# A change to a kernel

A Trainium2 kernel in raw Bass. Each change is traced through the code before it is run; then its result is given, and at the end why.

## The inputs

From the reference program:

~~~python
D_MODEL = 1024
BATCH = 1
SEQ = 512
DEPTH = 2
D_ATTN = 512
ATTN_HEADS = 4
ATTN_QK_DIM = 64
ATTN_V_DIM = 128
Q_BLOCK = 128
REL_BUCKETS = 32
REL_MAX_DISTANCE = 128
SUBLN_EPS = 1e-5
D_HYENA = 512
HYENA_ORDER = 2
HYENA_SHORT_CONV = 3
N_DIRS = 2
FILTER_BANDS = 16
FILTER_EMB = 2 * FILTER_BANDS + 1
FILTER_WIDTH = 64
FAST_DECAY_PCT = 0.3
SLOW_DECAY_PCT = 1.5
DECAY_TARGET = 1e-2
NORM_EPS = 1e-6
FILTER_CH = N_DIRS * HYENA_ORDER * D_HYENA
W_IN_COLS = 4 * D_ATTN + 4 * D_HYENA + 2 * D_MODEL
GDN_HEADS = 4
GDN_DK = 128
GDN_DV = 128
GDN_CHUNK = 64
CONV_K = 4
MLA_HEADS = 8
MLA_Q_LORA = 384
MLA_KV_LORA = 256
MLA_NOPE = 128
MLA_ROPE = 64
MLA_DV = 128
ROPE_THETA = 10000.0
LRU_WIDTH = 512
LRU_BLOCKS = 8
LRU_BW = LRU_WIDTH // LRU_BLOCKS
RG_C = 8.0
RMS_EPS = 1e-6
L2_EPS = 1e-6
GDN_WIDTH = GDN_HEADS * GDN_DV
MLA_WIDTH = MLA_HEADS * MLA_DV
MIX_WIDTH = GDN_WIDTH + MLA_WIDTH + LRU_WIDTH
MLA_QK = MLA_NOPE + MLA_ROPE
IN_WIDTH = sum(IN_SPLITS)
def setup_inputs(seed=0):
    out = dict(first_inputs(seed))
    for name, value in second_inputs(seed + 1).items():
        if name != "x":
            out[name + "_2"] = value
    return out
def setup_inputs(seed=0):
    import zlib
    import numpy as np
    out = dict(_drawn_inputs(seed))
    spreads = {}
    factors = {'conv_b': 6.359,
     'flt_b1': 3.507,
     'flt_b2': 2.712,
     'flt_freq': 8.0,
     'norm_gain_2': 8.0,
     'gdn_out_norm_2': 8.0,
     'mla_q_norm_2': 8.0,
     'mla_kv_norm_2': 8.0,
     'lru_conv_b_2': 4.9,
     'lru_b_r_2': 27.911,
     'lru_b_i_2': 8.0,
     'final_norm_2': 26.775}
    for name, (base, spread) in spreads.items():
        noise = np.random.default_rng([zlib.crc32(name.encode()), seed]).standard_normal(out[name].shape)
        drawn = base * np.exp(spread * noise) if base else spread * noise
        out[name] = __import__('jax').numpy.asarray(drawn.astype(out[name].dtype))
    for name, factor in factors.items():
        out[name] = (out[name] * factor).astype(out[name].dtype)
    return out
~~~

## The kernel

This version passes the check below. Parts that the changes do not touch are left out, as marked.

~~~python
import math
from contextlib import ExitStack
import numpy as np
import concourse.bass as bass
from concourse import mybir
ALU = mybir.AluOpType
ACT = mybir.ActivationFunctionType
AX = mybir.AxisListType
F32 = mybir.dt.float32
F32R = mybir.dt.float32r
P = 128
S = 512
D = 1024
KT = D // P
NT = S // P
DEPTH = 2
NCONST = 5
H = 4
# ... lines 19 to 22 left out
BUCKETS = 32
# ... lines 24 to 30 left out
MH = 8
QL, KVL = 384, 256
# ... lines 33 to 45 left out
SPLIT = ("u", "q", "k", "v", "za", "zh", "gh", "ga", "lx", "gc", "gba", "lz", "mq", "mkv", "gz", "mz",
# ... lines 47 to 53 left out
        n += k
    return at, n
COL_A, NCOL_A = columns([("pre", 8), ("post", 8), ("subln", 1), ("cw", 36), ("cb", 12), ("fb", 8)])
COL_B, NCOL_B = columns([("norm", 8), ("gw", 48), ("gout", 1), ("qn", 3), ("kvn", 2), ("lw", 16), ("lb", 4),
                         ("br", 4), ("bi", 4), ("ap", 4), ("fin", 8)])
CON, NCON = columns([("ident", P), ("incl", P), ("lvl", len(LEVELS) * P), ("neg", P), ("cos", S), ("sin", S),
                     ("t", NT)])
FILTER_OF = (1, 0)
FILTERS_AFTER = {5: (0, (0, 1)), 6: (0, (2, 3)), 9: (1, (0, 1)), 10: (1, (2, 3))}
SPECTRUM_AFTER = 8
BESIDE_HYENA = {
    (0, "ut"): [("q", 0)], (0, "us"): [("q", j) for j in range(1, 4)] + [("k", j) for j in range(4)] + [("v", 0)],
# ... lines 66 to 80 stand in the diff
        return [(kind, l, o, n) for n in range(8)]
    for l in range(DEPTH):
        jobs += [("ss", f"A{l}")] if l else []
        for j in range(12):
            jobs += [("mlp", l, j // 2)] if j in (0, 2, 4) else []
            jobs += [("u", l, j)]
            turn, tbs = FILTERS_AFTER.get(j, (0, ()))
            jobs += [("flt", l, turn, tb, d) for tb in tbs for d in range(DIRS)]
            jobs += transform("fs", l, 0) if j == SPECTRUM_AFTER else []
        for o in range(ORDERS):
            jobs += [("ut", l, o, tb) for tb in range(4)] + [(g, l, j) for g, j in BESIDE_HYENA[o, "ut"]]
            jobs += transform("fs", l, 1) if o == 0 else []
            jobs += transform("us", l, o) + [(g, l, j) for g, j in BESIDE_HYENA[o, "us"]]
            jobs += [("iy", l, o, ct) for ct in range(4)]
            jobs += [(g, l, j) for g, j in BESIDE_HYENA[o, "iy"]] if o == 0 else []
        jobs += [("vt", l, j) for j in range(4)] + [("zh", l, j) for j in range(2, 4)]
        todo = [(h, i) for h in range(H) for i in range(NT)]
        for n, (h, i) in enumerate(todo):
            if n == 0:
                jobs += [("s", l, h, i, 0), ("s", l, h, i, 1)]
            if n + 1 < len(todo):
# ... lines 102 to 108 stand in the diff
        jobs += [(g, l, j) for g in ("pa", "wo") for j in range(KT)] + [("ps", l)]
    for l in range(DEPTH):
        jobs += [("ss", f"B{l}")] + [("lx", l, j) for j in range(4)] + [("gc", l, j) for j in range(4)]
        jobs += [("lg", l, j, gate) for j in range(4) for gate in range(2)]
        jobs += [("gc", l, j) for j in range(4, 8)] + [("gba", l)] + [("gc", l, j) for j in range(8, 12)]
        jobs += [("lz", l, j) for j in range(4)] + [("l2", l, 0), ("mq", l, 0), ("l2", l, 1), ("mq", l, 1), ("mq", l, 2)]
        jobs += [("lb", l, j) for j in range(8)] + [("gN", l)]
        jobs += [("gB", l, h, 1) for h in range(H)] + [("mkv", l, 0)]
        jobs += [("gB", l, h, 0) for h in range(H)] + [("mkv", l, 1), ("mkv", l, 2)]
        jobs += [(g, l, tt) for g in ("kk", "qk") for tt in range(NT)]
        jobs += [("qs", l), ("ks", l)] + [("X0", l, tt) for tt in range(NT)]
        for n in range(1, len(LEVELS)):
            jobs += [("P", l, n, tt) for tt in range(NT)] + ([("qr", l, n - 3)] if n >= 3 else [])
            jobs += [(TURN_AT[n], l, tt) for tt in range(NT)] if n in TURN_AT else []
            jobs += [(g, l, n, tt) for tt in range(NT) for g in (("dXT", "dX") if n < len(LEVELS) - 1 else ("dXT",))]
        jobs += [("qr", l, 3)] + [(g, l, tt) for tt in range(NT) for g in ("w", "u_")]
# ... lines 125 to 135 stand in the diff
        jobs += [("mo", l, MH - 1)]
        jobs += [("mz", l, MH - 1)] + [("wo2", l, j) for j in range(KT)]
    return jobs + [("ss", "F")]
def weight_chunks():
    split, direct = [], []
    per = {"pa": 2, "ph": 2, "qr": 2, "qn": 2, "kn": 2, "vv": 2}
    for job in psum_plan():
        g, l, n = job[0], job[1], job[-1]
        if g == "wo2":
            split += [("wo2a", l, m) for m in {0: (0, 1), 1: ()}.get(n, (n,))]
        if g in SPLIT:
            split.append(job)
# ... lines 148 to 150 left out
def load_order():
# ... lines 152 to 154 left out
    todo = [(-9, "layer", 0), (-7, "transforms", 0), (-6, "bias rows", 0)]
# ... lines 156 to 158 left out
    for l in range(DEPTH):
        todo += [(at["flt", l, 0, 3, 1] + 0.3, "filter weights", l), (at["u", l, 9] + 0.3, "park", l),
                 (at["iy", l, 0, 3] + 0.3, "unpark", l),
                 (at["iy", l, 1, 3] + 0.3, "bias", l), (at["os", l, H - 1] + 0.3, "x in", f"A{l}"),
                 (at["ps", l] + 0.3, "x out", f"A{l}"), (at["mo", l, MH - 1] + 0.4, "x in", f"B{l}")]
        if l:
            todo += [(at["os", l - 1, H - 1] + 0.4, "layer", l), (at["wo2", l - 1, KT - 1] + 0.3, "x out", f"B{l - 1}")]
    todo += [(at["ps", DEPTH - 1] + 0.2, "gate blocks", 0), (at["mo", 0, MH - 1] + 0.3, "gate blocks", 1)]
# ... lines 167 to 169 left out
STEPS = {
# ... lines 171 to 175 left out
    "hg": (DEPTH, ORDERS), "yeo": (DEPTH, ORDERS, 4), "z_out": (DEPTH, ORDERS, 4), "zh_used": (DEPTH, 4),
# ... lines 177 to 179 left out
    "l2_inv": (DEPTH, 2), "on_inv": (DEPTH,), "z_silu": (DEPTH, 3), "kr_rot": (DEPTH,), "kr": (DEPTH,), "gc_mid": (DEPTH, 12),
# ... lines 181 to 185 left out
    "kr_hi": (DEPTH,), "kr_lo": (DEPTH,), "qr_hi": (DEPTH, MH), "qr_lo": (DEPTH, MH), "mmax": (DEPTH, MH, NT), "mp": (DEPTH, MH, NT), "mixed": (DEPTH, 12),
}
def program(nc, t):
    ctx = ExitStack()
    with ctx:
# ... lines 191 to 207 left out
        small = sb("small", [P, 64])
# ... lines 209 to 277 left out
        X, XT = view(rb, "X", 4, H, P), view(rb, "XT", 4, H, P)
# ... lines 279 to 289 left out
        qn, kn = view({"qn": rb["lt"]}, "qn", MH, S), view({"kn": rb["XT"]}, "kn", MH, S)
        vn, PT = view({"vn": rb["q"]}, "vn", MH, S), view({"PT": rb["qg"]}, "PT", 2, 4, S)
        ob, pm = view({"ob": rb["Pm"]}, "ob", MH, S), view(rb, "spare", 3, S)
        zm, zg = qn, kn
# ... lines 294 to 307 left out
        qr_parts = typed("qr_parts", rb["Pm"], MH * S).rearrange("p (h s) -> p h s", h=MH)
# ... lines 309 to 321 left out
        EPS6, EPS5, ZERO, EPSL, ONE = (small[:, n:n + 1] for n in range(5))
# ... lines 323 to 353 left out
        def after(name, *index):
            return steps[name], count(name, *index)
# ... lines 356 to 359 left out
        def full(*job):
            return bank_full[PLACE[job][0]], PLACE[job][1]
        def release(*job):
            return bank_read[PLACE[job][0]]
        def read(*job):
            return bank_read[PLACE[job][0]], PLACE[job][1]
        block = ctx.enter_context(nc.Block())
        @block.sync
        def _(sp):
# ... lines 369 to 374 left out
            for kind, n in load_order():
# ... lines 376 to 418 left out
                elif kind == "gate blocks":
                    sp.wait_ge(*(full("mo", n - 1, MH - 1) if n else full("ps", DEPTH - 1)))
                    sp.dma_start(lw[:, :, :, :], t["lru_w"][n]).then_inc(lru_in, 16)
                elif kind == "x in":
# ... lines 423 to 425 left out
                    else:
                        sp.wait_ge(*full("mo", l, MH - 1))
# ... lines 428 to 446 left out
        def _(pe):
# ... lines 448 to 522 left out
            for l in range(DEPTH):
# ... lines 524 to 542 left out
                def tile(g, j):
                    if g in SPLIT:
                        split_tile(g, l, j)
                        return
                    per, kt, src = {"pa": (2, 4, za), "ph": (2, 4, uc)}[g]
                    ps = take(g, l, j)
                    w = direct_w((g, l, j - j % per), kt)
                    for k in range(kt):
                        ins = mm(ps[:, 0:S], w[:, j % per, k, :], src[:, k, :], start=k == 0, stop=k == kt - 1)
                    ins.then_inc(filled(g, l, j), 1)
                def filter_spectrum(o):
                    if l == 0 and o == 0:
                        pe.wait_ge(dft_in, 32)
                    pe.wait_ge(*after("pq1", l, o, 3))
                    for n, sums in enumerate(FS_SUMS):
                        ps = take("fs", l, o, n)
                        for k, (m, pm_, r) in enumerate(sums):
                            ins = mm(ps[:, 0:512], dft[:, m, :], pq[:, pm_, r, :], start=k == 0, stop=k == len(sums) - 1)
                        ins.then_inc(filled("fs", l, o, n), 1)
# ... lines 562 to 567 stand in the diff
                for j in range(12):
                    if j in (2, 4):
                        network(j // 2)
                    if j == 0:
                        split_pair(("u", l, 0), ("u", l, 1), ph)
                    elif j > 1:
                        split_tile("u", l, j)
                    if j == 5:
                        pe.wait_ge(*after("mlp_sb", l, 2))
                    turn, tbs = FILTERS_AFTER.get(j, (0, ()))
                    if 0 in tbs:
                        pe.wait_ge(delta_in, 64 * l + 32 * (turn + 1))
# ... lines 580 to 583 left out
                for o in range(ORDERS):
                    if o:
                        pe.wait_ge(*after("z_out", l, 0, 3))
                    else:
                        for j in range(4):
                            pe.wait_ge(*read("u", l, j))
                    for tb in range(4):
                        ps = take("ut", l, o, tb)
                        for ct in range(4):
                            ins = nc.tensor.transpose(ps[:, ct * P:(ct + 1) * P], uc[:, ct, tb:S:RES], ident)
                        ins.then_inc(filled("ut", l, o, tb), 1)
                    for g, j in BESIDE_HYENA[o, "ut"]:
# ... lines 596 to 602 stand in the diff
                    out = [take("iy", l, o, ct) for ct in range(4)]
                    for r in (0, 2, 1, 3):
                        pe.wait_ge(*after("yeo", l, o, (0, 2, 1, 3).index(r)))
                        for ct in range(4):
                            for part in range(2):
                                ins = mm(out[ct][:, r * P:(r + 1) * P], YEO[:, r, part, ct * P:(ct + 1) * P],
                                         idft[:, r, part, :], start=part == 0, stop=part == 1)
                            if r == RES - 1:
                                ins.then_inc(filled("iy", l, o, ct), 1)
                    if o == 0:
                        for g, j in BESIDE_HYENA[o, "iy"]:
                            tile(g, j)
# ... lines 615 to 632 left out
                    ins.then_inc(filled("wt", l, h, i), 1)
                def values(h):
                    ps = take("o", l, h)
                    pe.wait_ge(*read("wt", l, h, NT - 1))
                    for kb in range(NT):
                        ins = mm(ps[:, 0:S], vA[:, h, kb * P:(kb + 1) * P], WT[:, h % 2, kb, :],
                                 start=kb == 0, stop=kb == NT - 1)
                    ins.then_inc(filled("o", l, h), 1)
                todo = [(h, i) for h in range(H) for i in range(NT)]
                pe.wait_ge(*read("vt", l, H - 1))
                scores(0, 0)
# ... lines 644 to 657 stand in the diff
                        tile("ga", j)
                    column_sums(("os", l, h), [(tmp[:, h % 2, :], ("o_sq", l, h))])
                for j in BEFORE_HEAD_NORM[H]:
                    tile("ga", j)
                pe.wait_ge(*after("ya", l, H - 1))
                for j in range(KT):
                    tile("pa", j)
                for j in range(KT):
                    split_tile("wo", l, j, parts=None if j else f"M{l}")
                column_sums(("ps", l), [(hs["A0"][:, 0, :], ("post_acc", l))])
            for l in range(DEPTH):
# ... lines 669 to 671 left out
                def tile(g, j=None):
                    if g in SPLIT:
                        split_tile(*((g, l) if j is None else (g, l, j)))
                        return
                    per, kt, src = {"qn": (2, 3, cq), "qr": (2, 3, cq), "kn": (2, 2, ckv)}[g]
                    ps = take(g, l, j)
                    w = direct_w((g, l, j - j % per), kt)
                    for k in range(kt):
                        ins = mm(ps[:, 0:S], w[:, j % per, k, :], src[:, k, :], start=k == 0, stop=k == kt - 1)
                    ins.then_inc(filled(g, l, j), 1)
# ... lines 682 to 684 left out
                def values_tile(h):
                    ps = take("vv", l, h)
                    w = direct_w(("vv", l, h - h % 2), 2)
# ... lines 688 to 691 left out
                    ins.then_inc(filled("vv", l, h), 1)
# ... lines 693 to 817 left out
                for ck in range(NC_):
# ... lines 819 to 833 left out
                        ps = take("su", l, ck)
                        for h in range(H):
                            ins = mm(ps[:, h * P:(h + 1) * P], kg[part, tt, h, :], vnew[part, tt % 2, h, :],
                                     start=True, stop=True)
                        ins.then_inc(filled("su", l, ck), 1)
                    for h in range(H):
                        ins = mm(out[:, h * CH:(h + 1) * CH], vnew[part, tt % 2, h, :], dtm[part, tt, h, part],
                                 start=False, stop=h == H - 1)
                    ins.then_inc(filled("oc", l, ck), 1)
                    for g, j in BESIDE_STATE[ck]:
                        if g == "vv":
# ... lines 845 to 863 stand in the diff
                        pe.wait_ge(*after("qr_lo", l, h))
                    turned = qr_parts[:, h, i * P:(i + 1) * P].bitcast(F32R)
                    mm(ps[:, 0:n], turned, kr_parts[:, 0, 0:n].bitcast(F32R), start=False, stop=False)
                    mm(ps[:, 0:n], turned, kr_parts[:, 1 + h % 2, 0:n].bitcast(F32R),
                       start=False, stop=True).then_inc(filled("ms", l, h, i), 1)
                def mturn(h, i):
                    ps = take("mt", l, h, i)
                    pe.wait_ge(*after("mp", l, h, i))
                    for kb in range(i + 1):
                        ins = nc.tensor.transpose(ps[:, kb * P:(kb + 1) * P], pm[:, (NT * h + i) % 3, kb * P:(kb + 1) * P], ident)
                    ins.then_inc(filled("mt", l, h, i), 1)
                def mvalues(h):
                    ps = take("mo", l, h)
                    pe.wait_ge(*read("mt", l, h, NT - 1))
                    for kb in range(NT):
                        ins = mm(ps[:, kb * P:S], vn[:, h, kb * P:(kb + 1) * P], PT[:, h % 2, kb, kb * P:S],
                                 start=kb == 0, stop=kb == NT - 1)
                    ins.then_inc(filled("mo", l, h), 1)
                todo = [(h, i) for h in range(MH) for i in range(NT)]
# ... lines 883 to 888 stand in the diff
                    for g, j in BESIDE_LATENT[n]:
                        tile(g, j)
                    mturn(h, i)
                    if i == 0 and h:
                        mvalues(h - 1)
                mvalues(MH - 1)
                tile("mz", MH - 1)
                own = [(oc_hi[:, j, :], oc_rest[:, j, :], ("oc_hi", l, j), ("oc_rest", l, j)) for j in range(4)] + \
                      [(oa_hi[:, j, :], oa_rest[:, j, :], ("oa_hi", l, j), ("oa_rest", l, j)) for j in range(4)]
                def own_half(j):
                    ps = take("wo2", l, j)
# ... lines 900 to 922 left out
        def _(act):
            a = nc.scalar.activation
            steps_done = [0]
            def link(ins):
                steps_done[0] += 1
                ins.then_inc(act_step, 1)
                act.wait_ge(act_step, steps_done[0])
# ... lines 930 to 953 left out
            def load_roots():
                link(a(small[:, 60:61], small[:, 4:5], ACT.Sqrt))
# ... lines 956 to 980 left out
            for l in range(DEPTH):
# ... lines 982 to 991 left out
                def keep(g, j):
                    dst = {"q": qA, "k": kA, "v": vA, "gh": PH, "ga": PA}[g]
                    await_split(g, l, j)
                    a(dst[:, j, :], bank(g, l, j)[:, 0:S], ACT.Copy, scale=0.125 if g == "q" else 1.0).then_inc(release(g, l, j), 1)
                    act.wait_ge(*read(g, l, j))
# ... lines 997 to 1002 left out
                def decays(turn, tbs):
# ... lines 1004 to 1006 left out
                    for tb in tbs:
# ... lines 1008 to 1011 left out
                        a(fls[tb % 2][:, 0:2, :], delta, ACT.Exp,
# ... lines 1013 to 1037 left out
                a(small[:, 12:14], small[:, 10:12], ACT.Exp).then_inc(up("lam_exp", l), 1)
# ... lines 1039 to 1048 left out
                def beside(g, j):
# ... lines 1050 to 1053 left out
                    else:
                        keep(g, j)
# ... lines 1056 to 1059 left out
                def gate_h(j):
                    await_split("zh", l, j)
                    if j >= 2:
                        act.wait_ge(*after("zh_used", l, j - 2))
                    a(tmp[:, j % 2, :], bank("zh", l, j)[:, 0:S], ACT.Silu).then_inc(release("zh", l, j), 1)
                    act.wait_ge(*read("zh", l, j))
                for o in range(ORDERS):
                    if o == 0:
                        act.wait_ge(*after("pq1", l, 1, 3))
                    for tb in range(4):
                        act.wait_ge(*full("ut", l, o, tb))
                        a(uN[:, tb, :], bank("ut", l, o, tb)[:, :], ACT.Copy).then_inc(release("ut", l, o, tb), 1)
                        act.wait_ge(*read("ut", l, o, tb))
                    for g, j in BESIDE_HYENA[o, "ut"]:
                        beside(g, j)
                    if o == 0:
                        filter_twos(1)
                    signal_twos(o)
                    for g, j in BESIDE_HYENA[o, "us"]:
                        beside(g, j)
                    if o == 0:
                        for g, j in BESIDE_HYENA[o, "iy"]:
                            beside(g, j)
                for h in range(H):
                    act.wait_ge(*full("vt", l, h))
# ... lines 1085 to 1090 stand in the diff
                        act.wait_ge(*after("lmax", l, h, i, cc))
                        a(LG[:, i % 2, cc, :], LG[:, i % 2, cc, :], ACT.Exp,
                                   bias=small[:, 20 + 2 * (i % 2) + cc:21 + 2 * (i % 2) + cc],
                                   accum_out=small[:, 24 + 2 * (i % 2) + cc:25 + 2 * (i % 2) + cc]).then_inc(up("exp", l, h, i, cc), 1)
                        act.wait_ge(*after("exp", l, h, i, cc))
                def keep_w(h, i):
                    act.wait_ge(*full("wt", l, h, i))
                    if i == 0 and h >= 2:
                        act.wait_ge(*full("o", l, h - 2))
                    a(WT[:, h % 2, :, i * P:(i + 1) * P],
                               bank("wt", l, h, i)[:, :].rearrange("p (k q) -> p k q", k=NT), ACT.Copy).then_inc(release("wt", l, h, i), 1)
                    act.wait_ge(*read("wt", l, h, i))
                def keep_values(h):
                    act.wait_ge(*full("o", l, h))
                    a(oA[:, h, :], bank("o", l, h)[:, 0:S], ACT.Copy).then_inc(release("o", l, h), 1)
                    act.wait_ge(*read("o", l, h))
                exps(0, 0)
# ... lines 1108 to 1115 stand in the diff
                        keep_values(h - 1)
                    if n == KT - 1:
# ... lines 1118 to 1124 stand in the diff
                        if sq >= 2:
                            act.wait_ge(*full("os", l, sq - 2))
                        a(tmp[:, sq % 2, :], oA[:, sq, :], ACT.Square).then_inc(up("o_sq", l, sq), 1)
                        act.wait_ge(*after("o_sq", l, sq))
                    for j in BEFORE_HEAD_NORM[h]:
                        keep("ga", j)
                    if h:
                        act.wait_ge(*after("ya", l, h - 1))
                    root(("os", l, h), P, EPS5)
                for j in BEFORE_HEAD_NORM[H]:
                    keep("ga", j)
                for half in range(2):
# ... lines 1137 to 1151 left out
            for l in range(DEPTH):
# ... lines 1153 to 1158 left out
                def keep(job, dst):
                    if job[0] in SPLIT:
                        await_split(*job)
                    else:
                        act.wait_ge(*full(*job))
                    a(dst, bank(*job)[:, 0:S], ACT.Copy).then_inc(release(*job), 1)
                    act.wait_ge(*read(*job))
# ... lines 1166 to 1186 left out
                link(a(small[:, 32:36], colB[:, l, COL_B["ap"]:COL_B["ap"] + 4], ACT.Abs))
                a(small[:, 36:40], small[:, 32:36], ACT.Exp, scale=-1.0).then_inc(up("lru_y", l), 1)
# ... lines 1189 to 1197 left out
                for j in range(4):
                    act.wait_ge(*after("loga", l, j))
                    a(la[:, j, :], lr[:, j, :], ACT.Exp).then_inc(up("la", l, j), 1)
# ... lines 1201 to 1210 left out
                link(a(tmp4[:, 1, :], tmp4[:, 1, :], ACT.Exp, scale=-1.0))
                a(small[0:H, 44:45], heads4[:, l, 0:1], ACT.Exp).then_inc(up("ga_y", l), 1)
# ... lines 1213 to 1238 left out
                keep(("mq", l, 0), cq[:, 0, :])
# ... lines 1240 to 1242 left out
                a(tmp4[:, 0, :], gates[:, 1, :], ACT.Exp).then_inc(up("exp_gc", l), 1)
                a(gates[:, 3, :], tmp4[:, 1, :], ACT.Exp).then_inc(up("exp_rest", l), 1)
                keep(("mq", l, 1), cq[:, 1, :])
                keep(("mq", l, 2), cq[:, 2, :])
                act.wait_ge(*full("gN", l))
                a(gN[:, :], bank("gN", l)[:, 0:64], ACT.Copy).then_inc(release("gN", l), 1)
                for h in range(H):
                    act.wait_ge(*full("gB", l, h, 1))
                    a(qg[:, h, :], bank("gB", l, h, 1)[:, 0:S], ACT.Exp).then_inc(up("egb", l, h), 1)
                keep(("mkv", l, 0), ckv[:, 0, :])
                for tt in range(NT):
                    act.wait_ge(*read("gB", l, H - 1, 1))
                    a(dtm[:, tt, :, :], dtm[:, tt, :, :], ACT.Exp).then_inc(up("dexp", l, tt), 1)
                keep(("mkv", l, 1), ckv[:, 1, :])
# ... lines 1257 to 1289 left out
                for ck in range(NC_):
                    keep(("qn", l, ck), qn[:, ck, :])
# ... lines 1292 to 1295 left out
                    for g, j in BESIDE_STATE[ck]:
                        keep((g, l, j), (kn if g == "kn" else vn)[:, j, :])
                for h in range(H):
                    a(onsq[:, h, :], oa[:, h, :], ACT.Square).then_inc(up("on_sq", l, h), 1)
                def turned_hi(h):
                    own = slice(ROPE * (h % 2), ROPE * (h % 2) + ROPE)
                    a(qr_parts[own, h, :].bitcast(F32R), qr[own, h // 2, :], ACT.Copy).then_inc(up("qr_hi", l, h), 1)
                act.wait_ge(*full("qn", l, MH - 1))
                act.wait_ge(*after("kr", l))
                a(kr_parts[:, 0, :].bitcast(F32R), kr, ACT.Copy).then_inc(up("kr_hi", l), 1)
                act.wait_ge(*after("qr_sb", l, 3))
# ... lines 1307 to 1320 stand in the diff
                    n = (i + 1) * P
                    act.wait_ge(*after("mmax", l, h, i))
                    m = (NT * h + i) % 3
                    a(pm[:, m, 0:n], bank("ms", l, h, i)[:, 0:n], ACT.Exp, scale=msc,
                               bias=small[:, 20 + m:21 + m], accum_out=small[:, 24 + m:25 + m]).then_inc(release("ms", l, h, i), 1)
                    act.wait_ge(*read("ms", l, h, i))
                def mkeep(h, i):
                    act.wait_ge(*full("mt", l, h, i))
                    if i == 0 and h >= 2:
                        act.wait_ge(*full("mo", l, h - 2))
                    a(PT[:, h % 2, 0:i + 1, i * P:(i + 1) * P],
                               bank("mt", l, h, i)[:, 0:(i + 1) * P].rearrange("p (k q) -> p k q", k=i + 1), ACT.Copy).then_inc(release("mt", l, h, i), 1)
                    act.wait_ge(*read("mt", l, h, i))
# ... lines 1334 to 1346 stand in the diff
                    if 8 <= n < 12:
                        act.wait_ge(*after("qr_lo", l, MH - 1))
                        a(oc_hi[:, n - 8, :].bitcast(F32R), oc[:, n - 8, :], ACT.Copy).then_inc(up("oc_hi", l, n - 8), 1)
                act.wait_ge(*read("gz", l, H - 1))
                a(zg[:, 0:4, :], zg[:, 0:4, :], ACT.Silu).then_inc(up("z_silu", l, 0), 1)
                a(zm[:, 0:4, :], zm[:, 0:4, :], ACT.Silu).then_inc(up("z_silu", l, 1), 1)
                act.wait_ge(*full("ms", l, MH - 1, NT - 1))
                for h in range(4):
                    act.wait_ge(*after("mixed", l, h))
                    a(oa_hi[:, h, :].bitcast(F32R), oa[:, h, :], ACT.Copy).then_inc(up("oa_hi", l, h), 1)
                keep_values(MH - 1)
                keep(("mz", l, MH - 1), zm[:, MH - 1, :])
                a(zm[:, 4:8, :], zm[:, 4:8, :], ACT.Silu).then_inc(up("z_silu", l, 2), 1)
# ... lines 1360 to 1363 left out
        def _(dve):
            v = nc.vector
            steps_done = [0]
            def link(ins):
                steps_done[0] += 1
                ins.then_inc(dve_step, 1)
                dve.wait_ge(dve_step, steps_done[0])
# ... lines 1371 to 1373 left out
            for n, val in enumerate((1e-6, 1e-5, 0.0, 1.0, 1.0)):
                link(v.memset(small[:, n:n + 1], val))
# ... lines 1376 to 1412 left out
            for l in range(DEPTH):
# ... lines 1414 to 1417 left out
                for n in range(2):
                    v.tensor_tensor_reduce(tmp[:, n, 0:64], lamv[:, 2 * n, :], lamv[:, 2 * n + 1, :], 1.0, 0.0,
                                                    ALU.mult, ALU.add, small[:, 10 + n:11 + n]).then_inc(up("lam_sums", l, n), 1)
# ... lines 1421 to 1490 left out
                link(v.tensor_tensor(small[:, 14:15], small[:, 12:13], small[:, 13:14], ALU.subtract))
                link(v.tensor_scalar(small[:, 15:16], small[:, 14:15], LAM_INIT[l], None, ALU.add))
                link(v.tensor_scalar(small[:, 16:17], ca("subln"), 1.0 - LAM_INIT[l], None, ALU.mult))
# ... lines 1494 to 1540 left out
                for ct in range(4):
                    dve.wait_ge(*read("zh", l, ct))
                    v.tensor_tensor(uc[:, ct, :], uc[:, ct, :], tmp[:, ct % 2, :], ALU.mult).then_inc(up("zh_used", l, ct), 1)
                    dve.wait_ge(*after("zh_used", l, ct))
                dve.wait_ge(bias_in, 32 + 16 * (l + 1))
                todo = [(h, i) for h in range(H) for i in range(NT)]
                def logits(h, i):
                    for cc in range(2):
# ... lines 1549 to 1551 left out
                        v.tensor_tensor_reduce(LG[:, i % 2, cc, :], bank("s", l, h, i, cc)[:, 0:S],
                                                        biasT[:, h, b0:b0 + S], 1.0, -3.0e38, ALU.add, ALU.max,
                                                        small[:, 17 + cc:18 + cc]).then_inc(release("s", l, h, i, cc), 1)
                        dve.wait_ge(*read("s", l, h, i, cc))
                        v.tensor_scalar(small[:, 20 + n:21 + n], small[:, 17 + cc:18 + cc], -1.0, None,
                                                 ALU.mult).then_inc(up("lmax", l, h, i, cc), 1)
                        dve.wait_ge(*after("lmax", l, h, i, cc))
                def weigh(h, i):
                    dve.wait_ge(*after("exp", l, h, i, 0))
                    dve.wait_ge(*after("exp", l, h, i, 1))
                    n = 24 + 2 * (i % 2)
                    link(v.reciprocal(small[:, 28:30], small[:, n:n + 2]))
                    link(v.tensor_tensor(small[:, 30:31], small[:, 29:30], small[:, 15:16], ALU.mult))
                    link(v.tensor_scalar(LG[:, i % 2, 1, :], LG[:, i % 2, 1, :], small[:, 30:31], None, ALU.mult))
                    if (h, i) >= (0, 2):
                        ph_, pi = todo[todo.index((h, i)) - 2]
                        dve.wait_ge(*full("wt", l, ph_, pi))
                    v.scalar_tensor_tensor(WW[:, i % 2, :], LG[:, i % 2, 0, :], small[:, 28:29],
                                                    LG[:, i % 2, 1, :], ALU.mult, ALU.subtract).then_inc(up("w", l, h, i), 1)
                    dve.wait_ge(*after("w", l, h, i))
                logits(0, 0)
                for n, (h, i) in enumerate(todo):
# ... lines 1574 to 1581 stand in the diff
                for h in range(H):
                    dve.wait_ge(*read("os", l, h))
                    dve.wait_ge(*read("za", l, h))
                    recip()
                    link(v.scalar_tensor_tensor(oA[:, h, :], oA[:, h, :], small[:, 16:17], rs[:, :], ALU.mult,
                                                    ALU.mult))
                    v.tensor_tensor(za[:, h, :], za[:, h, :], oA[:, h, :], ALU.mult).then_inc(up("ya", l, h), 1)
                    dve.wait_ge(*after("ya", l, h))
                for j in range(KT):
                    dve.wait_ge(*full("pa", l, j))
                    dve.wait_ge(*after("ga_sig", l, j // 4))
                    v.tensor_tensor(PA[:, j, :], bank("pa", l, j)[:, 0:S], PA[:, j, :], ALU.mult).then_inc(release("pa", l, j), 1)
# ... lines 1594 to 1618 left out
            for l in range(DEPTH):
# ... lines 1620 to 1647 left out
                log1p_of(small[:, 36:40], small[:, 46:50], small[:, 50:54], small[:, 54:58])
                ap4 = colB[:, l, COL_B["ap"]:COL_B["ap"] + 4]
                link(v.tensor_scalar(small[:, 46:50], ap4, -1.0, 0.0, ALU.mult, ALU.max))
                link(v.tensor_tensor(small[:, 54:58], small[:, 54:58], small[:, 46:50], ALU.add))
                link(v.tensor_scalar(small[:, 54:58], small[:, 54:58], -8.0, None, ALU.mult))
                for j in range(0, 4):
                    conv(j)
                for j in range(4):
                    dve.wait_ge(*read("lg", l, j, 0))
                    v.tensor_scalar(lr[:, j, :], lr[:, j, :], small[:, 54 + j:55 + j], None, ALU.mult).then_inc(up("loga", l, j), 1)
# ... lines 1658 to 1687 left out
                link(v.tensor_scalar(gates[:, 3, :], gates[:, 3, :], small[0:H, 44:45], -1.0, ALU.mult, ALU.mult))
# ... lines 1689 to 1837 left out
                def turned_lo(h):
                    own = slice(ROPE * (h % 2), ROPE * (h % 2) + ROPE)
                    other = slice(ROPE * (1 - h % 2), ROPE * (1 - h % 2) + ROPE)
                    dve.wait_ge(*after("qr_hi", l, h))
                    v.tensor_tensor(qr_parts[other, h, :].bitcast(F32R), qr[own, h // 2, :], qr_parts[own, h, :],
                                    ALU.subtract).then_inc(up("qr_lo", l, h), 1)
                dve.wait_ge(*after("kr_hi", l))
                link(v.memset(kr_parts[:, 1:3, :], 0.0))
                link(v.tensor_tensor(kr_parts[0:ROPE, 1, :].bitcast(F32R), kr[0:ROPE, :], kr_parts[0:ROPE, 0, :], ALU.subtract))
                v.tensor_tensor(kr_parts[ROPE:P, 2, :].bitcast(F32R), kr[ROPE:P, :], kr_parts[ROPE:P, 0, :],
                                ALU.subtract).then_inc(up("kr_lo", l), 1)
                for h in range(6):
                    turned_lo(h)
                dve.wait_ge(*read("on", l))
# ... lines 1852 to 1863 stand in the diff
                    dve.wait_ge(*full("ms", l, h, i))
                    ps = bank("ms", l, h, i)
                    link(v.tensor_tensor(ps[:, i * P:(i + 1) * P], ps[:, i * P:(i + 1) * P], neg, ALU.add))
                    link(v.tensor_reduce(small[:, 17:18], ps[:, 0:(i + 1) * P], AX.X, ALU.max))
                    m = (NT * h + i) % 3
                    v.tensor_scalar(small[:, 20 + m:21 + m], small[:, 17:18], -msc, None, ALU.mult).then_inc(up("mmax", l, h, i), 1)
                    dve.wait_ge(*after("mmax", l, h, i))
                def mweigh(h, i):
                    n = (i + 1) * P
                    dve.wait_ge(*read("ms", l, h, i))
                    m = (NT * h + i) % 3
                    link(v.reciprocal(small[:, 28:29], small[:, 24 + m:25 + m]))
                    v.tensor_scalar(pm[:, m, 0:n], pm[:, m, 0:n], small[:, 28:29], None, ALU.mult).then_inc(up("mp", l, h, i), 1)
                    dve.wait_ge(*after("mp", l, h, i))
                mlogits(*todo[0])
                mlogits(*todo[1])
                for n, (h, i) in enumerate(todo):
# ... lines 1881 to 1886 stand in the diff
                                        ALU.subtract).then_inc(up("oc_rest", l, n - 10), 1)
                for j in range(8):
                    dve.wait_ge(*after("z_silu", l, j // 4))
                    if j < 4:
                        dve.wait_ge(*read("nb", l, j))
                        v.tensor_tensor(oa[:, j, :], oa[:, j, :], zg[:, j, :], ALU.mult).then_inc(up("mixed", l, j), 1)
                    else:
                        dve.wait_ge(*read("mo", l, j - 4))
                        v.tensor_tensor(ob[:, j - 4, :], ob[:, j - 4, :], zm[:, j - 4, :], ALU.mult).then_inc(up("mixed", l, j), 1)
                for j in range(4):
                    dve.wait_ge(*after("oa_hi", l, j))
# ... lines 1898 to 1900 left out
                for j in range(4, MH):
                    dve.wait_ge(*read("mo", l, j))
                    v.tensor_tensor(ob[:, j, :], ob[:, j, :], zm[:, j, :], ALU.mult).then_inc(up("mixed", l, 4 + j), 1)
# ... lines 1904 to 1914 left out
        def _(pool):
# ... lines 1916 to 1930 left out
            for n in range(len(split)):
                for l in range(DEPTH):
                    if n == SPLIT_AT["mz", l, 0] + 2:
# ... lines 1934 to 1946 left out
def buckets():
    rel = np.arange(-(S - 1), S)
    nb = BUCKETS // 2
    exact = nb // 2
    n = np.abs(rel)
    nf = np.maximum(n, 1).astype(np.float32)
    large = exact + (np.log(nf / np.float32(exact)) / np.float32(math.log(128 / exact))
                     * np.float32(nb - exact)).astype(np.int32)
    b = np.where(rel > 0, nb, 0) + np.where(n < exact, n, np.minimum(large, nb - 1))
# ... lines 1956 to 1993 left out
def kernel(**inputs):
# ... lines 1995 to 2004 left out
    cut = dict(zip(("gq", "gk", "gv", "gb", "ga", "gz", "mq", "mkv", "mkr", "mz", "lx", "lz"),
                   np.split(w2, np.cumsum(widths)[:-1], axis=-1)))
    cut["pad"] = np.zeros((DEPTH, D, GATES - 2 * H), np.float32)
    cut["gba"] = np.concatenate([cut["gb"], cut["pad"], cut["ga"]], -1)
    cut["mkv"] = np.concatenate([cut["mkv"], cut["mkr"], cut["mkr"]], -1)
    cut["gc"] = np.concatenate([cut["gq"], cut["gk"], cut["gv"]], -1)
    first = dict(zip(("q", "k", "v", "za", "u", "zh", "ga", "gh"),
                     np.split(x["w_in"], np.cumsum((512, 512, 512, 512, 1536, 512, 1024))[:].tolist(), axis=-1)))
    uq = x["mla_w_uq_2"].reshape(DEPTH, QL, MH, P + ROPE)
    ukv = x["mla_w_ukv_2"].reshape(DEPTH, KVL, MH, 2 * P)
    whole = {**cut, **{g: first[g] for g in ("q", "k", "v", "za", "u", "zh", "gh")}}
    whole["ga_"] = first["ga"]
    whole.update(pa=x["w_pa"], ph=x["w_ph"], wo=x["w_out"], qn=uq[..., :P].reshape(DEPTH, QL, -1),
                 qr=uq[..., P:].reshape(DEPTH, QL, -1), kn=ukv[..., :P].reshape(DEPTH, KVL, -1),
                 vv=ukv[..., P:].reshape(DEPTH, KVL, -1))
    whole["wo2"] = np.concatenate([x["w_out_2"][:, 1536:], x["w_out_2"][:, :1536]], 1)
    def chunk(g, l, n, tiles=1, rows=slice(None)):
        w = whole["ga_" if g == "ga" else g][l][rows, n * P:(n + tiles) * P]
# ... lines 2023 to 2069 left out
~~~

## The check

Each version is built for the chip and then run in the instruction-level simulator with its race detector on. The run must end, and the outputs must be finite and agree with the reference within bounds. A version can fail by a data race, a semaphore race, a deadlock, NaN or inf, wrong values, a read of memory that it has not written, or a refusal by the build. The simulator fills memory that was never written with NaN and refuses most reads of bytes that still belong to an earlier tile. The race detector takes semaphore waits and drains, with what follows from them, as order. Queue order serves between TensorE's matmuls and transposes, except in the row-tile case below; on another engine it does not order a compute instruction's write after an earlier compute instruction's read, whatever the distance. It also counts as data races, when nothing orders them, two engines on one PSUM bank and 32-partition quadrant, reads included; two matmuls from different row tiles of one tiling mode into one bank and quadrant; and two Pool instructions in which different Q7 cores both read or both write the same 16 partitions, the cores being counted from each operand's start partition. A wait on an engine's compute instruction covers its earlier compute instructions. Most reads of SBUF or PSUM bytes last written under another tensor's name are refused, padding included.

## Change 1, to the kernel above

~~~diff
--- before.py
+++ after.py
@@ -66,15 +66,17 @@
     (0, "iy"): [("v", 1)], (1, "ut"): [],
     (1, "us"): [("v", 2), ("v", 3)] + [("za", j) for j in range(4)] + [("zh", 0), ("zh", 1)],
 }
-BESIDE_ATTENTION = [[("gh", n)] if n < KT else [("ph", n - KT)] for n in range(H * NT)]
+BESIDE_ATTENTION = [[("gh", 0), ("gh", 1)]] + [[("gh", n)] for n in range(2, KT)] + [[("ph", n)] for n in range(KT)] + [[("ga", 0)]]
 BESIDE_LATENT = [[] for _ in range(MH * NT)]
 for _h in range(1, MH):
     BESIDE_LATENT[NT * _h] = [("mz", _h - 1)]
 for _h, _n in enumerate((10, 18, 22, 26)):
     BESIDE_LATENT[_n] = [("gz", _h)]
+for _n in range(4):
+    BESIDE_LATENT[_n] = [("kn", 4 + _n)]
 BESIDE_STATE = [[("kn", n)] if n < 4 else [("vv", n - 4)] for n in range(NC_)]
 TURN_AT = {1: "vN", 2: "kN"}
-BEFORE_HEAD_NORM = [(1,), (2,), (3, 4), (5,), (6, 7)]
+BEFORE_HEAD_NORM = [(2,), (3,), (4,), (5,), (6, 7)]
 def psum_plan():
     jobs = [("ss", "A0")] + [("bias", h, half) for h in range(H) for half in range(2)]
     def transform(kind, l, o):
@@ -102,7 +104,7 @@
                 jobs += [("s", l, *todo[n + 1], 0), ("s", l, *todo[n + 1], 1)]
             jobs += [(g, l, j) for g, j in BESIDE_ATTENTION[n]]
             jobs += [("wt", l, h, i)] + ([("o", l, h - 1)] if i == 0 and h else [])
-        jobs += [("ga", l, 0), ("o", l, H - 1)]
+        jobs += [("ga", l, 1), ("o", l, H - 1)]
         for h in range(H):
             jobs += [("ga", l, j) for j in BEFORE_HEAD_NORM[h]] + [("os", l, h)]
         jobs += [("ga", l, j) for j in BEFORE_HEAD_NORM[H]]
@@ -125,11 +127,11 @@
         for ck in range(NC_):
             jobs += [("vn", l, ck), ("qn", l, ck), ("oc", l, ck)] + ([("su", l, ck)] if ck < NC_ - 1 else [])
             jobs += [(g, l, j) for g, j in BESIDE_STATE[ck]]
-        jobs += [("kn", l, h) for h in range(4, MH)] + [("on", l)]
-        jobs += [("vv", l, h) for h in range(4, MH)] + [("nb", l, h) for h in range(H)]
+        jobs += [("on", l)]
+        jobs += [("vv", l, h) for h in range(4, MH)]
         todo = [(h, i) for h in range(MH) for i in range(NT)]
         for n, (h, i) in enumerate(todo):
-            jobs += ([("ms", l, h, i), ("ms", l, *todo[1])] if n == 0 else [])
+            jobs += ([("ms", l, h, i), ("ms", l, *todo[1])] + [("nb", l, j) for j in range(H)] if n == 0 else [])
             jobs += ([("ms", l, *todo[n + 2])] if n + 2 < len(todo) else [])
             jobs += [(g, l, j) for g, j in BESIDE_LATENT[n]]
             jobs += [("mt", l, h, i)] + ([("mo", l, h - 1)] if i == 0 and h else [])
@@ -562,6 +564,7 @@
                 def signal_spectrum(o):
                     for n, (part, r) in enumerate(US_SUMS):
                         ps = take("us", l, o, n)
+                        pe.wait_ge(*read("ut", l, o, r))
                         mm(ps[:, 0:512], dft[:, 4 * part + r, :], uN[:, r, :], start=True,
                            stop=True).then_inc(filled("us", l, o, n), 1)
                 network(0)
@@ -596,7 +599,6 @@
                         tile(g, j)
                     if o == 0:
                         filter_spectrum(1)
-                    pe.wait_ge(*read("ut", l, o, 3))
                     signal_spectrum(o)
                     for g, j in BESIDE_HYENA[o, "us"]:
                         tile(g, j)
@@ -644,14 +646,14 @@
                 for n, (h, i) in enumerate(todo):
                     if n + 1 < len(todo):
                         scores(*todo[n + 1])
-                    if n == KT:
-                        pe.wait_ge(*after("zh_used", l, 3))
                     for g, j in BESIDE_ATTENTION[n]:
+                        if (g, j) == ("ph", 0):
+                            pe.wait_ge(*after("zh_used", l, 3))
                         tile(g, j)
                     turn_w(h, i)
                     if i == 0 and h:
                         values(h - 1)
-                tile("ga", 0)
+                tile("ga", 1)
                 values(H - 1)
                 for h in range(H):
                     for j in BEFORE_HEAD_NORM[h]:
@@ -845,19 +847,18 @@
                             values_tile(j)
                         else:
                             tile(g, j)
-                for h in range(4, MH):
-                    tile("kn", h)
                 row_sums(("on", l), [onsq[:, h, :] for h in range(H)], [("on_sq", l, h) for h in range(H)])
                 for h in range(4, MH):
                     values_tile(h)
-                for h in range(H):
+                def head_norm(h):
                     ps = take("nb", l, h)
-                    if h == 0:
-                        pe.wait_ge(*after("on_inv", l))
+                    pe.wait_ge(*after("on_inv", l))
                     broadcast(ps, h, 0).then_inc(filled("nb", l, h), 1)
                 def mscores(h, i):
                     n = (i + 1) * P
                     ps = take("ms", l, h, i)
+                    if h >= 4 and i == 0:
+                        pe.wait_ge(*read("kn", l, h))
                     mm(ps[:, 0:n], qn[:, h, i * P:(i + 1) * P], kn[:, h, 0:n], start=True, stop=False)
                     if i == 0:
                         pe.wait_ge(*after("kr_lo", l))
@@ -883,6 +884,8 @@
                 pe.wait_ge(*read("vv", l, MH - 1))
                 mscores(*todo[0])
                 mscores(*todo[1])
+                for h in range(H):
+                    head_norm(h)
                 for n, (h, i) in enumerate(todo):
                     if n + 2 < len(todo):
                         mscores(*todo[n + 2])
@@ -1085,6 +1088,7 @@
                     a(vA[:, h, :], bank("vt", l, h)[:, 0:S], ACT.Copy).then_inc(release("vt", l, h), 1)
                 for j in range(2, 4):
                     gate_h(j)
+                link(a(small[:, 60:61], small[:, 4:5], ACT.Exp))
                 todo = [(h, i) for h in range(H) for i in range(NT)]
                 def exps(h, i):
                     for cc in range(2):
@@ -1108,8 +1112,8 @@
                 for n, (h, i) in enumerate(todo):
                     if n + 1 < len(todo):
                         exps(*todo[n + 1])
-                    if n < KT:
-                        for g, j in BESIDE_ATTENTION[n]:
+                    for g, j in BESIDE_ATTENTION[n]:
+                        if g != "ph":
                             keep(g, j)
                     keep_w(h, i)
                     if i == 0 and h:
@@ -1118,7 +1122,7 @@
                         for half in range(2):
                             gates_ = PH[:, 4 * half:4 * half + 4, :]
                             a(gates_, gates_, ACT.Sigmoid).then_inc(up("gh_sig", l, half), 1)
-                keep("ga", 0)
+                keep("ga", 1)
                 keep_values(H - 1)
                 for h in range(H):
                     for sq in ((0, 1), (2,), (3,), ())[h]:
@@ -1307,14 +1311,13 @@
                 act.wait_ge(*read("vn", l, NC_ - 1))
                 turned_hi(0)
                 turned_hi(1)
-                for h in range(4, MH):
-                    keep(("kn", l, h), kn[:, h, :])
-                    turned_hi(h - 2)
+                turned_hi(2)
+                turned_hi(3)
                 row_root(("on", l), row_q, P)
+                link(a(small[:, 60:61], small[:, 4:5], ACT.Exp))
                 for h in range(4, MH):
                     keep(("vv", l, h), vn[:, h, :])
-                    if h < 6:
-                        turned_hi(h + 2)
+                    turned_hi(h)
                 todo = [(h, i) for h in range(MH) for i in range(NT)]
                 msc = float((P + ROPE) ** -0.5)
                 def mexps(h, i):
@@ -1334,13 +1337,14 @@
                 def keep_values(h):
                     act.wait_ge(*full("mo", l, h))
                     a(ob[:, h, :], bank("mo", l, h)[:, 0:S], ACT.Copy).then_inc(release("mo", l, h), 1)
+                act.wait_ge(*full("nb", l, H - 1))
                 mexps(*todo[0])
                 mexps(*todo[1])
                 for n, (h, i) in enumerate(todo):
                     if n + 2 < len(todo):
                         mexps(*todo[n + 2])
                     for g, j in BESIDE_LATENT[n]:
-                        keep((g, l, j), (zm if g == "mz" else zg)[:, j, :])
+                        keep((g, l, j), {"mz": zm, "gz": zg, "kn": kn}[g][:, j, :])
                     mkeep(h, i)
                     if i == 0 and h:
                         keep_values(h - 1)
@@ -1574,8 +1578,9 @@
                     if n + 1 < len(todo):
                         logits(*todo[n + 1])
                     weigh(h, i)
-                    if n >= KT:
-                        j = n - KT
+                    for g, j in BESIDE_ATTENTION[n]:
+                        if g != "ph":
+                            continue
                         dve.wait_ge(*full("ph", l, j))
                         dve.wait_ge(*after("gh_sig", l, j // 4))
                         v.tensor_tensor(PH[:, j, :], bank("ph", l, j)[:, 0:S], PH[:, j, :], ALU.mult).then_inc(release("ph", l, j), 1)
@@ -1852,12 +1857,10 @@
                 link(v.reciprocal(row_q, row_q))
                 link(v.memset(rows_all[:, 0, :], 0.0))
                 pair(0, row_q).then_inc(up("on_inv", l), 1)
-                for h in range(H):
+                def norm_head(h):
                     dve.wait_ge(*full("nb", l, h))
                     v.scalar_tensor_tensor(oa[:, h, :], oa[:, h, :], cb("gout"), bank("nb", l, h)[:, 0:S],
                                            ALU.mult, ALU.mult).then_inc(release("nb", l, h), 1)
-                turned_lo(6)
-                turned_lo(7)
                 todo = [(h, i) for h in range(MH) for i in range(NT)]
                 msc = float((P + ROPE) ** -0.5)
                 def mlogits(h, i):
@@ -1881,6 +1884,11 @@
                     mweigh(h, i)
                     if n + 2 < len(todo):
                         mlogits(*todo[n + 2])
+                    if n < 2:
+                        norm_head(2 * n)
+                        norm_head(2 * n + 1)
+                    if n in (4, 5):
+                        turned_lo(n + 2)
                     if 10 <= n < 14:
                         dve.wait_ge(*after("oc_hi", l, n - 10))
                         v.tensor_tensor(oc_rest[:, n - 10, :].bitcast(F32R), oc[:, n - 10, :], oc_hi[:, n - 10, :],
~~~

### Trace

1. Hunks in order.
   - Tables: `BESIDE_ATTENTION`, `BESIDE_LATENT[0..3]` and `BEFORE_HEAD_NORM` move gh 1–7, ph and ga one step earlier, and kn 4–7 into the latent loop.
   - `psum_plan`: "ga" 1 stands before the last "o"; kn leaves the place before "on"; nb follows the first two ms. `PLACE` shifts.
   - TensorE: a wait per r in `signal_spectrum` replaces one wait on ut 3; the zh_used wait is tied to ("ph", 0); `tile("ga", 1)`; kn loop removed; `head_norm`; new wait on `read("kn", l, h)`.
   - ScalarE: two Exp writes of `small[:, 60:61]`; gh/ga kept from the table; `turned_hi` regrouped; wait on nb 3; kn kept in the latent loop.
   - VectorE: ph from the table; `norm_head` at n 0 and 1; `turned_lo(6)` and `(7)` at n 4 and 5.

2. Does the attention plan match the queues? The table has 1 + 6 + 8 + 1 = 16 entries, as H*NT. n=0: gh0, gh1; n=1: gh2; n=6: gh7; n=7: ph0; n=14: ph7; n=15: ga0. Then come ga1, o3, and ga 2, 3, 4, 5, (6, 7). TensorE issues scores(n+1), the entry, turn_w; the plan lists s, the entry, wt. ScalarE keeps gh0..7, ga0, ga1 in that order. The sequences agree.

3. Can n=7 lock? VectorE does logits(8), weigh(7), then waits ph0 and gh_sig 0. ScalarE at n=7 does exps(8), keep_w(7), then the sigmoids under `n == KT - 1`; gh7 was kept at n=6. exps(8) needs logits(8), already issued, and keep_w(7) needs weigh(7), issued before the wait. TensorE reaches ph0 after zh_used 3, which VectorE signals before any logits. No cycle, and uc is finished when ph0 reads it.

4. Is ga0 at n=15 written over live data? `keep` waits for the full bank, so scores(15), issued at n=14, are done. exps(15) ran at n=14, so logits(15) has read biasT. weigh(15) may still be using LG and WW while PA[:, 0] is written; the placement of PA is left out, and no printed line puts PA there. No fault is shown.

5. Is each uN slice ready for its product? `pe.wait_ge(*read("ut", l, o, r))` names the very r in `uN[:, r, :]`, and ScalarE's copy of tb=r makes that increment. For o=1 with eight banks in rotation, ut 0–3 are followed by us 0–7, so us4 would reuse a ut bank; ScalarE empties it without waiting on us. The removed ut 3 wait guarded only uN. Closed.

6. The Exp writes to column 60 read `small[:, 4:5]`, set to 1.0 by the memset loop. Column 60 is otherwise `load_roots`' target, also on ScalarE and linked. `link` increments act_step and waits for it, so consecutive writes are ordered. The operands are legal [128, 1] SBUF columns.

7. Latent plan against TensorE: ms0, ms1, nb0–3, ms2, kn4, mt0, ms3, kn5, mt1, ms4, kn6, mt2. TensorE issues mscores twice, head_norm four times, then mscores(2), tile, mturn. ScalarE does mexps(2), keep kn4, mkeep. Equal.

8. Does holding four nb banks lock? Suppose a rotation over eight: ms0=0, ms1=1, nb=2..5, ms2=6, kn4=7, mt0=0, ms3=1, kn5=2, mt1=3, ms4=4, kn6=5. kn5 and mt1 need nb0 and nb1, read by VectorE at n=0 after mlogits(2), whose ms2 is already filled. ms4 and kn6 need nb2 and nb3, read at n=1 after mlogits(3); ms3 needs only bank 1, emptied by mexps(1). Each requirement precedes its waiter. The exact PLACE rule is left out.

9. Before that loop: VectorE's turned_lo(4) and (5) precede the "on" reciprocal and now need qr_hi 4 and 5, which ScalarE makes after row_root and keep vv4, vv5. TensorE fills "on" and vv 4–7 with no wait on on_inv. row_root comes before them on ScalarE, so nothing waits backwards. ScalarE's wait on nb 3 needs on_inv, which needs qr_hi 5; already issued. No cycle.

10. Can pm overwrite the head-norm rows? Formerly nb preceded ms on TensorE, so a full ms covered the nb products. Now ms0 fills first. `act.wait_ge(*full("nb", l, H - 1))` before `mexps(*todo[0])` restores that order.

11. kn 4–7: written by ScalarE at n=0..3, first read by mscores(4, 0), todo 16, issued at n=14, behind `pe.wait_ge(*read("kn", l, h))`. Heads 0–3 read only kn[0..3]. gz0 goes to zg[:, 0], the same bytes as kn[:, 0], at n=10, after head 0. The dictionary selects kn for "kn". Weight chunks are taken from psum_plan, so kn 4 follows the vv chunks there as on TensorE; the loader's lines are left out. ckv is now read until n=3, while pm and PT are being written. ckv was kept while qg was live, so it is not under the part of PT that lies on qg; whether it lies under the rest of PT or in "spare" is left out.

12. turned_lo(6) and (7) at n=4, 5: qr_hi 6 and 7 exist from the vv loop. mscores(6, 0) is issued at n=22 behind qr_lo. ScalarE's oc_hi at n=8 waits qr_lo 7, which VectorE signals at n=5 after mlogits(7); no cycle. keep_values(0) at n=4 writes ob[:, 0, :], in the bytes of qr_parts, while turned_lo(6) writes slot 6: disjoint. ob[:, 6] is written only after mo 6, hence after the scores of head 6. Increment order stays 0..7.

13. norm_head writes oa after `read("on")`, so after the squares read it. The later `mixed` multiply waits `read("nb", l, j)`, covering the same-engine dependency. nb and ms use different banks at once, so no bank collision is shown.

14. Every moved producer has a named wait before its consumer, and the bank walk has no cycle. The riskiest new accesses are the pm writes beside the late head-norm broadcasts, closed by the wait on nb 3, and the late kn reads, closed by `read("kn", l, h)`. Residual risk sits in left-out aliases of ckv, qr and PA. The forecast is a pass.

Verdict before the run: it passes the check (chance of passing: 80 in 100).

### Result

The version passed the check. It also gave the right result on a Trainium2 chip.

## Why change 1 passed

A near version deadlocked:

~~~text
DeadlockException: Deadlock detected!
simulate(): machine quiescent with 26 timeline(s) still parked — deadlock:
  core 0 I-12611: parked on SemWait { wait: SyncWait { sync_type: semaphore, id: 182, ant_name: Some("mmax"), wait_mode: sem_ge_imm, wait_value: Some(5), wait_reg: None }, receive_overhead_ns: 8 }
  core 0 I-16680: parked on SemWait { wait: SyncWait { sync_type: semaphore, id: 190, ant_name: Some("bank_full3"), wait_mode: sem_ge_imm, wait_value: Some(77), wait_reg: None }, receive_overhead_ns: 7 }
[cut]
~~~

From that version to this one:

~~~diff
--- before.py
+++ after.py
@@ -1885,6 +1885,7 @@
                     if n + 2 < len(todo):
                         mlogits(*todo[n + 2])
-                    if n < H:
-                        norm_head(n)
+                    if n < 2:
+                        norm_head(2 * n)
+                        norm_head(2 * n + 1)
                     if n in (4, 5):
                         turned_lo(n + 2)
~~~

The riskiest place is the release of the four head-norm banks. The plan puts `nb` 0 to 3 after the first two `ms`, then `ms` 2, `kn` 4, `mt` 0, `ms` 3, `kn` 5, `mt` 1, `ms` 4, `kn` 6. If jobs rotate over the eight PSUM banks (the `PLACE` lines are left out), `kn` 5, `mt` 1, `ms` 4 and `kn` 6 reuse the banks of `nb` 0, 1, 2 and 3.

VectorE runs `mlogits(*todo[n + 2])` before `norm_head`. With `norm_head(2 * n)` and `norm_head(2 * n + 1)`, `nb` 2 is read at n = 1 after `mlogits` of `ms` 3, so its bank is free before VectorE waits for `ms` 4.

The near version ran `norm_head(n)` for `n < H`. At n = 2 VectorE waited for `ms` 4 before reading `nb` 2, while `ms` 4 needed that bank: a cycle. The message fits: a wait for `mmax` to reach 5 is the fifth `mmax`, which `mexps` for `todo[4]` needs in layer 0. The wait on `bank_full3` is likely VectorE's for the same `ms`; the message does not name the engine or job.

The deciding rule comes from the code: a job reusing a bank needs its earlier reader to finish, and that reader must not stand behind a wait for the new job.

The trace in hindsight. Step 8 decided it: "ms4 and kn6 need nb2 and nb3, read at n=1 after mlogits(3)" is the requirement the near version broke. Step 1 is too broad in saying that `ga` moves one step earlier: only `ga` 0 to 3 do, while `ga` 4 to 7 keep their places. 

Step 8 rested on a supposed rotation over eight banks, since `PLACE` is left out; the near run fits that rotation without printing it. Steps 4, 10 and 11 leaned on left-out placements of `PA`, the head-norm rows and `ckv`; the pass shows no fault there. Step 14 named the `pm` writes and late `kn` reads as riskiest, while the run shows the bank release was the tight place. The passing version has no second fault that the check found, and the chip run gave the right result.

To carry over. When jobs are moved into a loop that shares rotating PSUM banks, walk the bank order and check that each old bank's reader is issued before its engine waits for the job that reuses that bank.
